# Two modulated transformer layers with feed-forward, grouped attention and gated delta rule

A Trainium2 kernel in raw Bass, and a series of changes to it. Each change is traced through the code, then its result is given.

The kernel runs two layers, each a feed-forward block, a mixing block that joins grouped softmax attention to a two-direction gated delta rule, and a second feed-forward block. The sync engine streams weights into the eight slots of `WS` and the bias and norm rows through `mod_rows`, and Pool streams the modulation weights through `ADA`. PE does the matmuls and transposes into the eight PSUM banks, ACT does the table functions and part of the PSUM evacuation, and DVE does most of the elementwise work and accumulates the next modulation in `acc`. Every engine runs its own program, and named semaphores whose counts grow through the whole kernel order them; `at(n, per, k)` gives the count for step `k` of trip `n`.

## The inputs

The reference program's inputs, by name, type and shape:

~~~text
x: float32 [1, 256, 1024]
c: float32 [1, 1024]
positions: int32 [1, 256]
w_ada: float32 [2, 1024, 9216]
b_ada: float32 [2, 9216]
norm_pre: float32 [2, 3, 1024]
norm_post: float32 [2, 3, 1024]
ffn_w_in: float32 [2, 2, 1024, 5632]
ffn_w_out: float32 [2, 2, 2816, 1024]
w_in: float32 [2, 1024, 7448]
conv_w: float32 [2, 5, 2304]
a_log: float32 [2, 2, 6]
dt_bias: float32 [2, 2, 6]
dn_norm_w: float32 [2, 128]
w_branch_att: float32 [2, 256, 1024]
w_branch_dn: float32 [2, 768, 1024]
w_out: float32 [2, 1024, 1024]
~~~

## The kernel

This version passes the check below. Parts that the changes do not touch are left out, as marked.

~~~python
from contextlib import ExitStack
import numpy as np
import concourse.bass as bass
from concourse import mybir
F32 = mybir.dt.float32
I32 = mybir.dt.int32
ALU = mybir.AluOpType
ACT = mybir.ActivationFunctionType
AX = mybir.AxisListType
P = 128
D = 1024
S = 256
DEPTH = 2
KC = D // P
TT = S // P
FFN = ((8 * D // 3 + 127) // 128) * 128
FC = FFN // P
UNITS = FC // 2
SUBS = 3
GROUPS = ((128, 1), (512, 4), (2048, 16))
NG = len(GROUPS)
AH, AE = 4, 64
AW = NG * AH * AE
DH, DE = 6, 128
DW = DH * DE
TAPS = 5
# ... lines 27 to 32 left out
N_IN = GD0 + D
EPS = 1e-6
NEG = -1e30
THETA = 10000.0
SD_ANGLE = 3 + 2 * 8
SD_COLS = SD_ANGLE + 3
LEVELS = 7
PAIRS = DH // 2
U_ALL = 15700
TWO_PI = 6.283185307179586
PI1, PI2 = 6.28125, 0.0019350051879882812
PI3 = TWO_PI - PI1 - PI2
ROUND = 12582912.0
FWD, BWD = 0, 1
FIRST = (0, 1)
SECOND = (1, 0)
C_ID = 0
C_INC = C_ID + P
C_AFTER = C_INC + 2 * P
C_LEVEL = C_AFTER + 2 * P
C_MASK = C_LEVEL + LEVELS * 2 * P
C_FREQ = C_MASK + TT * NG * S
C_ALL = C_FREQ + AE // 2
# ... lines 56 to 80 left out
def at(n, per, k):
    return n * per + k
def build(nc, x, c, positions, w_ada, b_ada, norm_pre, norm_post, ffn_w_in, ffn_w_out, w_in, conv_w,
          a_log, dt_bias, dn_norm_w, w_branch_att, w_branch_dn, w_out, table, out):
    with ExitStack() as ctx:
        def sb(name, shape, dt=F32):
            return ctx.enter_context(nc.sbuf_tensor(name, shape, dt))
        def sem(name):
            return ctx.enter_context(nc.semaphore(name))
        PS = ctx.enter_context(nc.psum_tensor("PS", [P, 8, 512], F32))
        def bank(b, n=1):
            return PS[:, b:b + n, :].rearrange("p b c -> p (b c)")
        X = sb("X", [P, TT, D])
        hT = sb("hT", [P, KC, S])
        WS = sb("WS", [P, 8, 2048])
        ADA = sb("ADA", [P, 2, 3 * D // 2])
# ... lines 97 to 101 left out
        CT = sb("CT", [P, C_ALL])
# ... lines 103 to 120 left out
        WBA = WBAf[:, :].rearrange("p (k n) -> p k n", k=KC)
        U = sb("U", [P, U_ALL])
# ... lines 123 to 129 left out
        def carve(n, start=None):
            if start is not None:
                top[0] = start
            a = top[0]
            top[0] += n
            assert top[0] <= U_ALL, top
            return U[:, a:a + n]
# ... lines 137 to 147 left out
        VW = carve(KC * NG * P, 4096).rearrange("p (k n) -> p k n", k=KC)
# ... lines 149 to 151 left out
        QT = carve(NG * S).rearrange("p (g s) -> p g s", g=NG)
        KT = carve(NG * S).rearrange("p (g s) -> p g s", g=NG)
# ... lines 154 to 180 left out
        R = carve(1024).rearrange(four, e=2, d=2, t=2)
        ET = carve(1024).rearrange(four, e=2, d=2, t=2)
        NB = carve(1024).rearrange(four, e=2, d=2, t=2)
        AT = carve(1024).rearrange(four, e=2, d=2, t=2)
# ... lines 185 to 187 left out
        DT = carve(1024).rearrange(four, e=2, d=2, t=2)
        A = carve(1024, 3072).rearrange(four, e=2, d=2, t=2)
        def flat(v):
            return v.rearrange("p e d t n -> p (e d t) n")
# ... lines 192 to 195 left out
        names = ("layer_done sd sa ones_ok pad_ok x_in table_in rows_in pos_in gpost_in ada_land0 ada_land1 bias_in acc_zero ada_step modps mod_ok "
                 "setup_pe setup_dve setup_act ssq_ok rms_ok rr_ok xn_ok xt_ok hT_ok "
                 "in_land0 in_land1 out_land0 out_land1 gu_ok sg_ok act_ok out_ok "
                 "pssq_ok prms_ok prr_ok ptmp_ok x_up qk_land v_land qkv_ok v_ok rot_s qt_ok qte kte "
                 "sc_ok sm_ok nm_ok p_ok pt_ok pte_ok pv_ok rd_ok oa_ok oat_ok oatT_ok "
                 "ba_in ba_ok cf_dve cf_act cumsum_ok "
                 "dn_land dn_ok cb_ok z_ok cv_s si_ok sq_ok ss_ok rs_ok rq_ok kqn_ok tk_ok ktok_ok vtok_ok kk_ok "
                 "cfp_ok R_ok et_ok ete_ok etm_ok nb_ok at_ok nbT_ok d1_s l_a l_A l_b l_DT l_c l_D "
                 "kg_ok kd_ok wu_ok wT_ok vn1_ok s_ok St_ok v2_ok vn2_ok qS_ok qSs_ok o_ok ob_ok oss_ok orms_ok orr_ok "
                 "on_ok og_ok ogT_ok odn_ok fin_land0 fin_land1 fin_ok sgm_ok yT_s fout_ok stored").split()
        s = {n: sem(n) for n in names}
        def rows(w, k0, n0, n):
            return w[k0:k0 + KC * P, n0:n0 + n]
        block = ctx.enter_context(nc.Block())
        @block.sync
        def _(sp):
            def kview(w, n0, n):
                return w[:, bass.ds(n0, n)].rearrange("(k p) n -> p k n", p=P)
            def ffn_in(l, f, u, par):
                for half in range(2):
                    dst = WS[:, 4 * par + half, :].rearrange("p (k n) -> p k n", k=KC)
                    src = kview(ffn_w_in[l, f], u * 256 + half * FFN, 256)
                    sp.dma_start(dst, src).then_inc(s[f"in_land{par}"], 16)
            def ffn_out(l, f, u, par):
                dst = WS[:, 4 * par + 2, :].rearrange("p (c n) -> p c n", c=2)
                src = ffn_w_out[l, f, bass.ds(u * 256, 256), :].rearrange("(c p) n -> p c n", p=P)
                sp.dma_start(dst, src).then_inc(s[f"out_land{par}"], 16)
            def mod_rows(a, l, sub):
                sp.wait_ge(s["acc_zero"], a + 1)
                sp.dma_start(acc[0:1, :], b_ada[bass.ds(l, 1), sub * 3 * D:(sub + 1) * 3 * D]).then_inc(s["bias_in"], 16)
                sp.wait_ge(s["mod_ok"], a)
                sp.dma_start(gpost[:, :], norm_post[bass.ds(l, 1), sub, :].to_broadcast([P, D])
                             ).then_inc(s["gpost_in"], 16)
            def ffn(l, f, a, l_mod, sub):
                n = 2 * l + f
                for u in range(3):
                    if u == 2:
                        mod_rows(a, l_mod, sub)
                        sp.wait_ge(s["gu_ok"], at(n, UNITS, 1))
                    ffn_in(l, f, u, u % 2)
                    if u == 2:
                        sp.wait_ge(s["out_ok"], at(n, UNITS, 1))
                    ffn_out(l, f, u, u % 2)
                with sp.Fori(0, 4) as i:
                    for j in range(2):
                        u = i * 2 + 3 + j
                        sp.wait_ge(s["gu_ok"], at(n, UNITS, i * 2 + 2 + j))
                        ffn_in(l, f, u, (1 + j) % 2)
                        sp.wait_ge(s["out_ok"], at(n, UNITS, i * 2 + 2 + j))
                        ffn_out(l, f, u, (1 + j) % 2)
            def attention(l):
                mod_rows(l * 3 + 2, l, 2)
                sp.wait_ge(s["out_ok"], at(l, 2 * UNITS, UNITS))
                sp.dma_start(WBA, kview(w_in[l], B0, 24)).then_inc(s["ba_in"], 16)
                sp.dma_start(alogb, a_log.rearrange("l d h -> l (d h)")[bass.ds(l, 1), :].to_broadcast([P, 12])
                             ).then_inc(s["ba_in"], 16)
                sp.dma_start(dtbb, dt_bias.rearrange("l d h -> l (d h)")[bass.ds(l, 1), :].to_broadcast([P, 12])
                             ).then_inc(s["ba_in"], 16)
                sp.dma_start(nw, dn_norm_w[bass.ds(l, 1), :].to_broadcast([P, P])).then_inc(s["ba_in"], 16)
                for jj in range(2):
                    if jj == 1:
                        sp.wait_ge(s["qkv_ok"], at(l, 8, 4))
                    for g in range(NG):
                        dst = WS[:, 4 + g, :].rearrange("p (k w n) -> p k w n", k=KC, w=2)
                        for w, off in ((0, Q0), (1, K0)):
                            src = kview(w_in[l], jj * P + off + g * AH * AE, P)
                            sp.dma_start(dst[:, :, w, :], src).then_inc(s["qk_land"], 16)
                    for g in range(NG):
                        src = kview(w_in[l], jj * P + V0 + g * AH * AE, P)
                        sp.dma_start(VW[:, :, g * P:(g + 1) * P], src).then_inc(s["v_land"], 16)
            def delta(l):
                def load(pp):
                    for y in range(4):
                        dst = WS[:, y, :].rearrange("p (k n) -> p k n", k=KC)
                        src = kview(w_in[l], pp * 256 + DN0 + y * DW, 256)
                        sp.dma_start(dst, src).then_inc(s["dn_land"], 16)
                load(0)
                with sp.Fori(1, PAIRS) as pp:
                    sp.wait_ge(s["dn_ok"], at(l * PAIRS + pp, 4, 0))
                    load(pp)
            def final(l):
                for v in range(4):
                    p = v % 2
                    if v == 0:
                        sp.wait_ge(s["dn_ok"], at(l, PAIRS * 4, PAIRS * 4))
                    elif v == 1:
                        sp.wait_ge(s["qkv_ok"], at(l, 8, 8))
                    else:
                        sp.wait_ge(s["fout_ok"], at(l, 4, v - 1))
                    for k, n0 in enumerate((GA0, GD0)):
                        dst = WS[:, 4 * p + k, :].rearrange("p (k n) -> p k n", k=KC)
                        sp.dma_start(dst, kview(w_in[l], v * 256 + n0, 256)).then_inc(s[f"fin_land{p}"], 16)
                    dst = WS[:, 4 * p + 2, :].rearrange("p (k n) -> p k n", k=KC)
                    sp.dma_start(dst[:, 0:2], kview(w_branch_att[l], v * 256, 256)).then_inc(s[f"fin_land{p}"], 16)
                    sp.dma_start(dst[:, 2:8], kview(w_branch_dn[l], v * 256, 256)).then_inc(s[f"fin_land{p}"], 16)
                    dst = WS[:, 4 * p + 3, :].rearrange("p (c n) -> p c n", c=2)
                    src = w_out[l, v * 256:v * 256 + 256, :].rearrange("(c p) n -> p c n", p=P)
                    sp.dma_start(dst, src).then_inc(s[f"fin_land{p}"], 16)
            sp.dma_start(CT[:, :], table).then_inc(s["table_in"], 16)
            sp.dma_start(rowsb[0:48, :], norm_pre.rearrange("l s (k p) -> (l s k) p", p=P)).then_inc(s["rows_in"], 16)
            sp.dma_start(rowsb[48:56, :], c.rearrange("b (k p) -> (b k) p", p=P)).then_inc(s["rows_in"], 16)
            for l in range(DEPTH):
                sp.dma_start(cvrows[0:90, l, :], conv_w[l].rearrange("a (k p) -> (a k) p", p=P)).then_inc(s["rows_in"], 16)
            with nc.allow_non_contiguous_dma(reason="256 positions, once"):
                sp.dma_start(posi[:, :], positions.rearrange("b (t p) -> p (b t)", p=P)).then_inc(s["pos_in"], 16)
            mod_rows(0, 0, 0)
            sp.dma_start(X[:, :, :], x.rearrange("b (t p) d -> p (b t) d", p=P)).then_inc(s["x_in"], 16)
            with sp.Fori(0, DEPTH) as l:
                sp.wait_ge(s["layer_done"], l + 1)
                ffn(l, 0, l * 3 + 1, l, 1)
                attention(l)
                delta(l)
                final(l)
                sp.wait_ge(s["fout_ok"], at(l, 4, 4))
                ffn(l, 1, l * 3 + 3, l * -1 + 1, 0)
            sp.wait_ge(s["x_up"], DEPTH * SUBS * TT)
            sp.dma_start(out.rearrange("b (t p) d -> p (b t) d", p=P), X[:, :, :]).then_inc(s["stored"], 16)
            sp.wait_ge(s["stored"], 16)
        @block.gpsimd
        def _(pool):
            def ada(a, l, sub):
                pool.wait_ge(s["ada_step"], at(a, 2 * KC, 0))
                for k in range(2 * KC):
                    if k >= 2:
                        pool.wait_ge(s["ada_step"], at(a, 2 * KC, k - 1))
                    n0 = sub * 3 * D + (k % 2) * (3 * D // 2)
                    pool.dma_start(ADA[:, k % 2, :], w_ada[l, k // 2 * P:(k // 2 + 1) * P, n0:n0 + 3 * D // 2]
                                   ).then_inc(s[f"ada_land{k % 2}"], 16)
            def pair(n):
                pool.wait_ge(s["cfp_ok"], at(n, 2, 2))
                for e in range(2):
                    g = cf[:, 1].rearrange("p t d e -> p d t e")[:, :, :, e:e + 1].to_broadcast([P, 2, TT, P])
                    nc.gpsimd.tensor_tensor(R[:, e], inc.rearrange("p d (o n) -> p d o n", o=1).to_broadcast([P, 2, TT, P]),
                                            g, ALU.mult).then_inc(s["R_ok"], 1)
                for e in range(2):
                    pool.wait_ge(s["ete_ok"], at(n, 2, e + 1))
                    for d in range(2):
                        nc.gpsimd.tensor_tensor(ET[:, e, d, :, :], ET[:, e, d, :, :],
                                                inc[:, d:d + 1, :].to_broadcast([P, TT, P]), ALU.mult
                                                ).then_inc(s["etm_ok"], 1)
            ada(0, 0, 0)
            with pool.Fori(0, DEPTH) as l:
                ada(l * 3 + 1, l, 1)
                pool.wait_ge(s["hT_ok"], at(l * 3 + 1, KC, KC))
                ada(l * 3 + 2, l, 2)
                with pool.Fori(0, PAIRS) as pp:
                    pair(l * PAIRS + pp)
                ada(l * 3 + 3, l * -1 + 1, 0)
        @block.tensor
        def _(pe):
            mm = nc.tensor.matmul
            tr = nc.tensor.transpose
            def mod_sums(a, sub):
                pe.wait_ge(s["ada_step"], at(a, 2 * KC, 2 * KC))
                for j in range(2 * KC):
                    mm(PS[:, 0, j:j + 1], acc[:, j * P:(j + 1) * P], ones[:, 0:1], start=True, stop=True)
                for h in range(2):
                    last = mm(PS[:, 1 + h, :], ones[:, :], acc[:, 2 * D + h * 512:2 * D + (h + 1) * 512],
                              start=True, stop=True)
                last.then_inc(s["modps"], 1)
            def norm(m):
                pe.wait_ge(s["mod_ok"], m + 1)
                for t in range(TT):
                    pe.wait_ge(s["xn_ok"], at(m, TT, t + 1))
                    for k in range(KC):
                        last = tr(PS[:, k // 2, (k % 2) * S + t * P:(k % 2) * S + (t + 1) * P],
                                  xn[:, t, k * P:(k + 1) * P], ident)
                    last.then_inc(s["xt_ok"], 1)
# ... lines 364 to 387 left out
                into_hidden(n, 1, 0, 1)
                out_of_hidden(n, 0, 0, 0, first=True)
                into_hidden(n, 2, 1, 0)
                out_of_hidden(n, 1, 0, 1)
                with pe.Fori(0, 4) as i:
                    into_hidden(n, i * 2 + 3, i + 1, 1)
                    out_of_hidden(n, i * 2 + 2, i + 1, 0)
                    into_hidden(n, i * 2 + 4, i + 2, 0)
                    out_of_hidden(n, i * 2 + 3, i + 1, 1)
                out_of_hidden(n, UNITS - 1, 5, 0, final=True)
            def attention(l):
                with pe.Fori(0, 2) as jj:
                    n = l * 2 + jj
                    pe.wait_ge(s["hT_ok"], at(l * 3 + 1, KC, KC))
                    pe.wait_ge(s["qk_land"], at(n, 96, 96))
                    for g in range(NG):
                        w = WS[:, 4 + g, :].rearrange("p (k n) -> p k n", k=KC)
                        for t in range(TT):
                            for kc in range(KC):
                                last = mm(PS[:, 2 * t + g // 2, (g % 2) * 256:(g % 2) * 256 + 256],
                                          hT[:, kc, t * P:(t + 1) * P], w[:, kc, :],
                                          start=(kc == 0), stop=(kc == KC - 1))
                        last.then_inc(s["qkv_ok"], 1)
                    pe.wait_ge(s["v_land"], at(n, 48, 48))
                    for t in range(TT):
                        for kc in range(KC):
                            last = mm(PS[:, 4 + t, 0:NG * P], hT[:, kc, t * P:(t + 1) * P], VW[:, kc, :],
                                      start=(kc == 0), stop=(kc == KC - 1))
                    last.then_inc(s["qkv_ok"], 1)
                    pe.wait_ge(s["rot_s"], at(n, 4, 4))
                    for w, b in ((0, 6), (1, 0)):
                        to = bank(b, 2)
                        for g in range(NG):
                            for t in range(TT):
# ... lines 422 to 427 left out
                    def scores(i):
                        hh, q = i // 2, i % 2
                        if i >= 2:
                            pe.wait_ge(s["sm_ok"], at(n, 4, i - 1))
                        for g in range(NG):
                            last = mm(PS[:, 2 + 2 * (i % 2) + g // 2, (g % 2) * S:(g % 2) * S + S],
                                      QT[hh * AE:(hh + 1) * AE, g, q * P:(q + 1) * P],
                                      KT[hh * AE:(hh + 1) * AE, g, :], start=True, stop=True)
                        last.then_inc(s["sc_ok"], 1)
                    def turn(i):
                        pe.wait_ge(s["p_ok"], at(n, 4, i + 1))
                        if i >= 1:
                            pe.wait_ge(s["pte_ok"], at(n, 4, i))
                        to = bank(6, 2)
                        for j in range(2 * NG):
                            last = tr(to[:, j * P:(j + 1) * P], sm[:, i % 2, j * P:(j + 1) * P], ident)
                        last.then_inc(s["pt_ok"], 1)
                    def values(i):
                        hh = i // 2
                        pe.wait_ge(s["pte_ok"], at(n, 4, i + 1))
                        if i >= 2:
                            pe.wait_ge(s["oa_ok"], at(n, 4, i - 1))
                        for j in range(2 * NG):
                            g, kt = j // 2, j % 2
                            last = mm(PS[:, i % 2, i * AE:(i + 1) * AE], prT[:, i % 2, j * P:(j + 1) * P],
                                      vat[:, kt, g * P + hh * AE:g * P + (hh + 1) * AE],
                                      start=(j == 0), stop=(j == 2 * NG - 1))
                        last.then_inc(s["pv_ok"], 1)
                    scores(0)
                    scores(1)
# ... lines 458 to 466 left out
                    values(3)
                    pe.wait_ge(s["oa_ok"], at(n, 4, 4))
                for q in range(2):
                    for c in range(2):
# ... lines 471 to 485 left out
            def pair(l, pp):
# ... lines 487 to 529 left out
                def at4(b, e, d, t):
                    return PS[:, b + e, (2 * d + t) * P:(2 * d + t + 1) * P]
# ... lines 532 to 565 left out
                def one(b, e, d):
                    return PS[:, b, (2 * e + d) * P:(2 * e + d + 1) * P]
# ... lines 568 to 579 left out
                pe.wait_ge(s["St_ok"], n + 1)
                pe.wait_ge(s["wT_ok"], n + 1)
                for e, d in both:
                    mm(one(5, e, d), DT[:, e, d, SECOND[d], :], vtok[:, e, SECOND[d], :], start=True, stop=False)
                    last = mm(one(5, e, d), wT[:, 2 * e + d, :], St[:, 2 * e + d, :], start=False, stop=True)
                last.then_inc(s["v2_ok"], 1)
                for e, d in both:
                    t = SECOND[d]
# ... lines 588 to 602 left out
            def final(l):
                def gates(v):
# ... lines 605 to 610 left out
                    for b in range(2):
                        w = WS[:, 4 * p + b, :].rearrange("p (k n) -> p k n", k=KC)
                        for c in range(2):
                            for kc in range(KC):
                                last = mm(PS[:, b, c * S:(c + 1) * S], w[:, kc, c * P:(c + 1) * P], hT[:, kc, :],
                                          start=(kc == 0), stop=(kc == KC - 1))
                    last.then_inc(s["fin_ok"], 1)
                    w = WS[:, 4 * p + 2, :].rearrange("p (k n) -> p k n", k=KC)
                    for c in range(2):
# ... lines 620 to 622 left out
                        for k in range(DH):
                            last = mm(PS[:, 3, c * S:(c + 1) * S], w[:, 2 + k, c * P:(c + 1) * P], odnT[:, k, :],
                                      start=(k == 0), stop=(k == DH - 1))
                    last.then_inc(s["fin_ok"], 1)
                def product(v):
                    p = v % 2
                    pe.wait_ge(s["yT_s"], at(l, 12, 3 * v + 3))
                    for c in range(2):
                        for t in range(TT):
                            for h in range(2):
                                last = mm(PS[:, 4 + 2 * t + h, :], yT[:, p, c, t * P:(t + 1) * P],
                                          WS[:, 4 * p + 3, c * D + h * 512:c * D + (h + 1) * 512],
                                          start=(v == 0 and c == 0), stop=(v == 3 and c == 1))
                    last.then_inc(s["fout_ok"], 1)
                for v in range(4):
                    gates(v)
# ... lines 639 to 664 left out
        def _(act_):
            fn = nc.scalar.activation
            def roots(src, m, done_sq, done_rms):
                for t in range(TT):
                    fn(junk[:, t, :], src(t), ACT.Square, accum_out=ssq[:, t:t + 1]).then_inc(s[done_sq], 1)
                act_.wait_ge(s[done_sq], at(m, TT, TT))
                fn(rms[:, :], ssq[:, :], ACT.Sqrt, bias=eps[:, 0:1], scale=1.0 / D).then_inc(s[done_rms], 1)
            def norm(m):
                roots(lambda t: X[:, t, :], m, "ssq_ok", "rms_ok")
                act_.wait_ge(s["xt_ok"], at(m, TT, TT))
                for k in (2, 3, 6, 7):
                    fn(hT[:, k, :], PS[:, k // 2, (k % 2) * S:(k % 2) * S + S], ACT.Identity,
                       bias=modB[:, k:k + 1], scale=modA[:, k:k + 1]).then_inc(s["hT_ok"], 1)
            def silu_unit(n, u, par):
                act_.wait_ge(s["gu_ok"], at(n, UNITS, u + 1))
                if not isinstance(u, int) or u >= 2:
                    act_.wait_ge(s["act_ok"], at(n, UNITS, u - 1))
                fn(sg[:, par, :], PS[:, 2 * par, :], ACT.Silu).then_inc(s["sg_ok"], 1)
            def ffn(n, m):
                for u in range(3):
                    silu_unit(n, u, u % 2)
                with act_.Fori(0, 4) as i:
                    silu_unit(n, i * 2 + 3, 1)
                    silu_unit(n, i * 2 + 4, 0)
                act_.wait_ge(s["out_ok"], at(n, UNITS, UNITS))
                roots(lambda t: bank(4 + 2 * t, 2), m, "pssq_ok", "prms_ok")
                act_.wait_ge(s["x_up"], at(m, TT, TT))
            def attention(l):
                with act_.Fori(0, 2) as jj:
                    n = l * 2 + jj
                    act_.wait_ge(s["qkv_ok"], at(n, 4, 4))
                    fn(vat[:, :, :], PS[:, 4:6, 0:NG * P], ACT.Copy).then_inc(s["v_ok"], 1)
                    act_.wait_ge(s["qt_ok"], at(n, 2, 1))
                    fn(QT.rearrange("p g s -> p (g s)"), bank(6, 2)[:, 0:NG * S], ACT.Copy).then_inc(s["qte"], 1)
                    def soft(i):
                        act_.wait_ge(s["nm_ok"], at(n, 4, i + 1))
                        fn(sm[:, i % 2, :], sm[:, i % 2, :], ACT.Exp, bias=nmx[:, i:i + 1],
                           accum_out=den[:, i:i + 1]).then_inc(s["p_ok"], 1)
                    def turned(i):
                        act_.wait_ge(s["pt_ok"], at(n, 4, i + 1))
                        if i >= 2:
                            act_.wait_ge(s["pv_ok"], at(n, 4, i - 1))
                        fn(prT[:, i % 2, :], bank(6, 2)[:, 0:768], ACT.Copy).then_inc(s["pte_ok"], 1)
                    soft(0)
                    for i in range(1, 4):
                        soft(i)
                        turned(i - 1)
                    turned(3)
                act_.wait_ge(s["oat_ok"], l + 1)
                fn(oattT[:, :, :].rearrange("p c s -> p (c s)"), PS[:, 1, :], ACT.Copy).then_inc(s["oatT_ok"], 1)
            def coefficients(l):
                act_.wait_ge(s["ba_ok"], l + 1)
                ba = PS[:, 7, 0:48].rearrange("p (t n) -> p t n", t=2)
                fn(raw[:, :, 0:12], ba[:, :, 0:12], ACT.Exp, scale=-1.0).then_inc(s["cf_act"], 1)
                fn(ea, alogb, ACT.Exp).then_inc(s["cf_act"], 1)
                act_.wait_ge(s["cf_dve"], at(l, 5, 3))
                fn(ta, al, ACT.Abs).then_inc(s["cf_act"], 1)
                act_.wait_ge(s["cf_act"], at(l, 7, 3))
                fn(ta, ta, ACT.Exp, scale=-1.0).then_inc(s["cf_act"], 1)
                act_.wait_ge(s["cf_act"], at(l, 7, 4))
                fn(ta, ta, ACT.Ln, bias=ones[:, 0:1]).then_inc(s["cf_act"], 1)
                act_.wait_ge(s["cumsum_ok"], l + 1)
                for w in range(2):
                    fn(coef[:, 2 + w].rearrange("p t d h -> p d t h"),
                       PS[:, 6, w * 24:(w + 1) * 24].rearrange("p (d t h) -> p d t h", d=2, t=2),
                       ACT.Exp).then_inc(s["cf_act"], 1)
            def pair(l, pp):
                n = l * PAIRS + pp
                for y in range(3):
                    act_.wait_ge(s["dn_ok"], at(n, 4, y + 1))
                    fn(cb[:, 2 * y:2 * y + 2, 2:2 + S], PS[:, y, :].rearrange("p (e s) -> p e s", e=2),
                       ACT.Copy).then_inc(s["cb_ok"], 1)
                act_.wait_ge(s["dn_ok"], at(n, 4, 4))
                fn(zs.rearrange("p t n -> p (t n)"), PS[:, 3, :], ACT.Silu).then_inc(s["z_ok"], 1)
                for y in range(3):
                    act_.wait_ge(s["cv_s"], at(n, 30, 10 * (y + 1)))
                    fn(qs[:, 2 * y:2 * y + 2, :], qs[:, 2 * y:2 * y + 2, :], ACT.Silu).then_inc(s["si_ok"], 1)
                act_.wait_ge(s["si_ok"], at(n, 3, 2))
                fn(sq, qs[:, 0:4, :].rearrange("p i s -> p (i s)"), ACT.Square).then_inc(s["sq_ok"], 1)
                act_.wait_ge(s["ss_ok"], n + 1)
                fn(rs, bank(4, 2), ACT.Sqrt, bias=eps[:, 0:1]).then_inc(s["rs_ok"], 1)
                for e in range(2):
                    act_.wait_ge(s["et_ok"], at(n, 2, e + 1))
                    fn(ET[:, e].rearrange("p d t n -> p (d t n)"), PS[:, e, :], ACT.Exp).then_inc(s["ete_ok"], 1)
                act_.wait_ge(s["tk_ok"], n + 1)
                fn(ktok.rearrange("p e t n -> p (e t n)"), PS[:, 6, :], ACT.Copy).then_inc(s["ktok_ok"], 1)
                with act_.Fori(0, LEVELS - 2) as v:
                    for e in range(2):
                        act_.wait_ge(s["l_c"], n * 2 * (LEVELS - 2) + 2 * v + e + 1)
                        fn(Dm[:, e].rearrange("p d t n -> p (d t n)"), PS[:, 6 + e, :], ACT.Copy).then_inc(s["l_D"], 1)
                act_.wait_ge(s["wu_ok"], at(n, 2, 2))
                fn(wT.rearrange("p j n -> p (j n)"), PS[:, 2, :], ACT.Copy).then_inc(s["wT_ok"], 1)
                act_.wait_ge(s["s_ok"], n + 1)
                fn(St.rearrange("p j n -> p (j n)"), PS[:, 4, :], ACT.Copy).then_inc(s["St_ok"], 1)
                act_.wait_ge(s["qS_ok"], n + 1)
                for e in range(2):
                    for t in range(TT):
                        d = SECOND.index(t)
                        last = fn(qS[:, 2 * e + t, :], PS[:, 6, (2 * e + t) * P:(2 * e + t + 1) * P], ACT.Copy,
                                  scale=cf[:, 2, t, d, e:e + 1])
                last.then_inc(s["qSs_ok"], 1)
                act_.wait_ge(s["ob_ok"], n + 1)
                for j in range(4):
                    last = fn(qS[:, j, :], ob[:, j, :], ACT.Square, accum_out=oss[:, j:j + 1])
                last.then_inc(s["oss_ok"], 1)
                act_.wait_ge(s["oss_ok"], n + 1)
                fn(orms, oss, ACT.Sqrt, bias=eps[:, 0:1], scale=1.0 / DE).then_inc(s["orms_ok"], 1)
                act_.wait_ge(s["ogT_ok"], n + 1)
                fn(odnT[:, bass.ds(pp * 2, 2), :], PS[:, 2, :].rearrange("p (e s) -> p e s", e=2),
                   ACT.Copy).then_inc(s["odn_ok"], 1)
            def final(l, m):
                for v in range(4):
                    act_.wait_ge(s["fin_ok"], at(l, 8, 2 * v + 1))
                    if v >= 1:
                        act_.wait_ge(s["yT_s"], at(l, 12, 3 * v - 1))
                    fn(sgm, bank(0, 2), ACT.Sigmoid).then_inc(s["sgm_ok"], 1)
                act_.wait_ge(s["fout_ok"], at(l, 4, 4))
                roots(lambda t: bank(4 + 2 * t, 2), m, "pssq_ok", "prms_ok")
                act_.wait_ge(s["x_up"], at(m, TT, TT))
            act_.wait_ge(s["sd"], SD_ANGLE)
# ... lines 785 to 800 left out
        def _(dve):
            v = nc.vector
            def ada_block(a, kc, half):
                dve.wait_ge(s[f"ada_land{half}"], (a * KC + kc + 1) * 16)
                if not (isinstance(kc, int) and kc == 0 and half == 0):
                    dve.wait_ge(s["ada_step"], a * 2 * KC + kc * 2 + half)
                cols_ = slice(half * (3 * D // 2), (half + 1) * (3 * D // 2))
                v.scalar_tensor_tensor(acc[:, cols_], ADA[:, half, :],
                                       ccol[:, kc:kc + 1] if isinstance(kc, int) else ccol[:, bass.ds(kc, 1)],
                                       acc[:, cols_], ALU.mult, ALU.add).then_inc(s["ada_step"], 1)
# ... lines 811 to 822 left out
            def norm(m):
                dve.wait_ge(s["rms_ok"], m + 1)
                v.reciprocal(rr[:, :], rms[:, :]).then_inc(s["rr_ok"], 1)
                dve.wait_ge(s["rr_ok"], m + 1)
                for t in range(TT):
                    v.tensor_scalar(xn[:, t, :], X[:, t, :], rr[:, t:t + 1], None, ALU.mult).then_inc(s["xn_ok"], 1)
                dve.wait_ge(s["xt_ok"], at(m, TT, TT))
                for k in (0, 1, 4, 5):
                    v.tensor_scalar(hT[:, k, :], PS[:, k // 2, (k % 2) * S:(k % 2) * S + S], modA[:, k:k + 1],
                                    modB[:, k:k + 1], ALU.mult, ALU.add).then_inc(s["hT_ok"], 1)
            def post(m):
                dve.wait_ge(s["prms_ok"], m + 1)
                v.reciprocal(rr[:, :], rms[:, :]).then_inc(s["prr_ok"], 1)
                dve.wait_ge(s["prr_ok"], m + 1)
                for t in range(TT):
# ... lines 838 to 843 left out
            def hidden(n, u, par):
                dve.wait_ge(s["sg_ok"], at(n, UNITS, u + 1))
                if not isinstance(u, int) or u >= 2:
                    dve.wait_ge(s["out_ok"], at(n, UNITS, u - 1))
                v.tensor_tensor(act[:, par, :], sg[:, par, :], PS[:, 2 * par + 1, :], ALU.mult
                                ).then_inc(s["act_ok"], 1)
            def ffn(n, a):
                for u in range(3):
                    hidden(n, u, u % 2)
                with dve.Fori(0, 4) as i:
                    for j in range(2):
                        dve.wait_ge(s["bias_in"], (a + 1) * 16)
                        for half in range(2):
                            ada_block(a, i * 2 + j, half)
                        hidden(n, i * 2 + 3 + j, 1 - j)
            def attention(l, a):
                with dve.Fori(0, 2) as jj:
                    n = l * 2 + jj
                    dve.wait_ge(s["bias_in"], (a + 1) * 16)
                    for j in range(KC // 2):
                        for half in range(2):
                            ada_block(a, jj * (KC // 2) + j, half)
                    dve.wait_ge(s["qkv_ok"], at(n, 4, 3))
                    for t in range(TT):
                        src = bank(2 * t, 2)[:, 0:768].rearrange("p (h w f) -> p h w f", w=2, f=AE // 2)
                        dst = rot[:, t, :].rearrange("p (h w f) -> p h w f", w=2, f=AE // 2)
                        tmp = [rtmp2[t][:, i, :].rearrange("p (h f) -> p h f", f=AE // 2) for i in range(4)]
                        cos = cs[:, 0, t:t + 1, :].to_broadcast([P, 12, AE // 2])
                        sin = cs[:, 1, t:t + 1, :].to_broadcast([P, 12, AE // 2])
                        v.tensor_tensor(tmp[0], src[:, :, 0, :], cos, ALU.mult)
                        v.tensor_tensor(tmp[1], src[:, :, 1, :], sin, ALU.mult)
                        v.tensor_tensor(tmp[2], src[:, :, 1, :], cos, ALU.mult)
                        v.tensor_tensor(tmp[3], src[:, :, 0, :], sin, ALU.mult).then_inc(s["rot_s"], 1)
                        dve.wait_ge(s["rot_s"], at(n, 4, 2 * t + 1))
                        v.tensor_tensor(dst[:, :, 0, :], tmp[0], tmp[1], ALU.subtract)
                        v.tensor_tensor(dst[:, :, 1, :], tmp[2], tmp[3], ALU.add).then_inc(s["rot_s"], 1)
                    dve.wait_ge(s["qt_ok"], at(n, 2, 2))
                    v.tensor_copy(KT.rearrange("p g s -> p (g s)"), bank(0, 2)[:, 0:NG * S]).then_inc(s["kte"], 1)
                    def masked(i):
                        q = i % 2
                        dve.wait_ge(s["sc_ok"], at(n, 4, i + 1))
                        if i >= 2:
                            dve.wait_ge(s["pt_ok"], at(n, 4, i - 1))
                        v.scalar_tensor_tensor(sm[:, i % 2, :], bank(2 + 2 * (i % 2), 2)[:, 0:768], float(AE) ** -0.5,
                                               amask[:, q, :], ALU.mult, ALU.add).then_inc(s["sm_ok"], 1)
                        dve.wait_ge(s["sm_ok"], at(n, 4, i + 1))
                        v.tensor_reduce(nmx[:, i:i + 1], sm[:, i % 2, :], AX.X, ALU.max, negate=True
                                        ).then_inc(s["nm_ok"], 1)
                    def divided(i):
                        hh, q = i // 2, i % 2
                        dve.wait_ge(s["pv_ok"], at(n, 4, i + 1))
                        v.reciprocal(rden[:, i:i + 1], den[:, i:i + 1]).then_inc(s["rd_ok"], 1)
                        dve.wait_ge(s["rd_ok"], at(n, 4, i + 1))
                        v.tensor_scalar(oatt[:, q, bass.ds(jj * P + hh * AE, AE)], PS[:, i % 2, i * AE:(i + 1) * AE],
                                        rden[:, i:i + 1], None, ALU.mult).then_inc(s["oa_ok"], 1)
                    masked(0)
                    masked(1)
                    masked(2)
                    divided(0)
                    masked(3)
                    divided(1)
                    divided(2)
                    divided(3)
            def coefficients(l):
# ... lines 908 to 910 left out
                dve.wait_ge(s["cf_dve"], at(l, 5, 1))
                v.reciprocal(coef[:, 0].rearrange("p t d h -> p t (d h)"), raw[:, :, 0:12]).then_inc(s["cf_dve"], 1)
                ba = PS[:, 7, 0:48].rearrange("p (t n) -> p t n", t=2)
                v.tensor_tensor(al, ba[:, :, 12:24], dtbb.rearrange("p (o n) -> p o n", o=1).to_broadcast([P, 2, 12]),
# ... lines 915 to 921 left out
            def over_tiles(mask):
                return mask.rearrange("p d (o n) -> p d o n", o=1).to_broadcast([P, 2, TT, P])
            def pair(l, pp):
# ... lines 925 to 934 left out
                v.memset(cb[:, :, S + 2:S + 4], 0.0).then_inc(s["pad_ok"], 1)
                dve.wait_ge(s["pad_ok"], n + 1)
                dve.wait_ge(s["cfp_ok"], at(n, 2, 2))
                for y in range(3):
                    dve.wait_ge(s["cb_ok"], at(n, 3, y + 1))
                    for a in range(TAPS):
                        for e in range(2):
                            i = 2 * y + e
                            if a == 0:
                                v.tensor_scalar(qs[:, i, :], cb[:, i, 0:S], cwp[:, 0, i:i + 1], None, ALU.mult
                                                ).then_inc(s["cv_s"], 1)
                                continue
                            dve.wait_ge(s["cv_s"], at(n, 30, 10 * y + 2 * (a - 1) + e + 1))
                            v.scalar_tensor_tensor(qs[:, i, :], cb[:, i, a:a + S], cwp[:, a, i:i + 1], qs[:, i, :],
                                                   ALU.mult, ALU.add).then_inc(s["cv_s"], 1)
                dve.wait_ge(s["rs_ok"], n + 1)
                v.reciprocal(rs, rs).then_inc(s["rq_ok"], 1)
                dve.wait_ge(s["rq_ok"], n + 1)
                for i in range(4):
                    e, w = i % 2, 1 - i // 2
                    v.scalar_tensor_tensor(kqn[:, e, :, w, :], qs[:, i, :].rearrange("p (t n) -> p t n", t=TT),
                                           float(DE) ** -0.5 if w else 1.0,
                                           rs[:, i * S:(i + 1) * S].rearrange("p (t n) -> p t n", t=TT),
                                           ALU.mult, ALU.mult).then_inc(s["kqn_ok"], 1)
                dve.wait_ge(s["tk_ok"], n + 1)
                v.tensor_copy(vtok.rearrange("p e t n -> p (e t n)"), PS[:, 7, :]).then_inc(s["vtok_ok"], 1)
                for e in range(2):
                    dve.wait_ge(s["kk_ok"], at(n, 2, e + 1))
                    dve.wait_ge(s["etm_ok"], at(n, 4, 2 * e + 2))
                    for d in range(2):
                        for t in range(TT):
                            v.scalar_tensor_tensor(NB[:, e, d, t, :], PS[:, 4 + e, t * 256:t * 256 + P],
                                                   cf[:, 0, t, d, e:e + 1], ET[:, e, d, t, :], ALU.mult, ALU.mult
# ... lines 968 to 1013 left out
                for e in range(2):
                    for d in range(2):
                        t = FIRST[d]
                        v.tensor_scalar(vn[:, e, d, t, :], PS[:, 3, (2 * e + d) * P:(2 * e + d + 1) * P],
                                        cf[:, 0, t, d, e:e + 1], None, ALU.mult).then_inc(s["vn1_ok"], 1)
                dve.wait_ge(s["v2_ok"], n + 1)
                for e in range(2):
                    for d in range(2):
# ... lines 1022 to 1028 left out
                dve.wait_ge(s["orms_ok"], n + 1)
                v.reciprocal(orr, orms).then_inc(s["orr_ok"], 1)
                dve.wait_ge(s["orr_ok"], n + 1)
                dve.wait_ge(s["ob_ok"], n + 1)
# ... lines 1033 to 1039 left out
            def final(l):
                for u in range(4):
                    dve.wait_ge(s["sgm_ok"], at(l, 4, u + 1))
                    dve.wait_ge(s["fin_ok"], at(l, 8, 2 * u + 2))
                    if u >= 1:
                        dve.wait_ge(s["yT_s"], at(l, 12, 3 * u))
# ... lines 1046 to 1048 left out
                    if u >= 2:
                        dve.wait_ge(s["fout_ok"], at(l, 4, u - 1))
                    v.tensor_tensor(yT[:, u % 2].rearrange("p c s -> p (c s)"), m1, m2, ALU.add
                                    ).then_inc(s["yT_s"], 1)
            made = [0]
            def link(instruction):
                made[0] += 1
                instruction.then_inc(s["sd"], 1)
                dve.wait_ge(s["sd"], made[0])
            v.memset(ones[:, :], 1.0).then_inc(s["layer_done"], 1)
            v.memset(acc[:, :], 0.0).then_inc(s["acc_zero"], 1)
            v.memset(eps[:, :], EPS).then_inc(s["setup_dve"], 1)
            dve.wait_ge(s["setup_dve"], 1)
            dve.wait_ge(s["pos_in"], 16)
# ... lines 1063 to 1067 left out
            W = TT * AE // 2
# ... lines 1069 to 1108 left out
_INS = ['x', 'c', 'positions', 'w_ada', 'b_ada', 'norm_pre', 'norm_post', 'ffn_w_in', 'ffn_w_out', 'w_in', 'conv_w',
        'a_log', 'dt_bias', 'dn_norm_w', 'w_branch_att', 'w_branch_dn', 'w_out']
def kernel(**inputs):
# ... lines 1112 to 1116 left out
    for name, a in given:
        arrays[f"in_{name}"] = a
        args.append(nc.dram_tensor(f"in_{name}", a.shape, mybir.dt.from_np(a.dtype), kind="ExternalInput").ap())
    out = nc.dram_tensor("out_x", (1, S, D), F32, kind="ExternalOutput").ap()
# ... lines 1121 to 1123 left out
~~~

## The check

Each version is built for the chip and then run in the instruction-level simulator with its race detector on. The run must end, and the outputs must be finite and agree with the reference within bounds. A version can fail by a data race (a PSUM bank conflict among them), a semaphore race, a deadlock, NaN or inf, wrong values, a read of memory that it has not written, or a refusal by the build. The simulator fills memory that was never written with NaN and refuses most reads of bytes that still belong to an earlier tile.

## Change 1, to the kernel above

~~~diff
--- before.py
+++ after.py
@@ -244,7 +244,6 @@
                         sp.wait_ge(s["out_ok"], at(n, UNITS, i * 2 + 2 + j))
                         ffn_out(l, f, u, (1 + j) % 2)
             def attention(l):
-                mod_rows(l * 3 + 2, l, 2)
                 sp.wait_ge(s["out_ok"], at(l, 2 * UNITS, UNITS))
                 sp.dma_start(WBA, kview(w_in[l], B0, 24)).then_inc(s["ba_in"], 16)
                 sp.dma_start(alogb, a_log.rearrange("l d h -> l (d h)")[bass.ds(l, 1), :].to_broadcast([P, 12])
@@ -264,6 +263,7 @@
                         src = kview(w_in[l], jj * P + V0 + g * AH * AE, P)
                         sp.dma_start(VW[:, :, g * P:(g + 1) * P], src).then_inc(s["v_land"], 16)
             def delta(l):
+                mod_rows(l * 3 + 2, l, 2)
                 def load(pp):
                     for y in range(4):
                         dst = WS[:, y, :].rearrange("p (k n) -> p k n", k=KC)
@@ -281,13 +281,15 @@
                     elif v == 1:
                         sp.wait_ge(s["qkv_ok"], at(l, 8, 8))
                     else:
-                        sp.wait_ge(s["fout_ok"], at(l, 4, v - 1))
+                        sp.wait_ge(s["fin_ok"], at(l, 8, 2 * (v - 1)))
                     for k, n0 in enumerate((GA0, GD0)):
                         dst = WS[:, 4 * p + k, :].rearrange("p (k n) -> p k n", k=KC)
                         sp.dma_start(dst, kview(w_in[l], v * 256 + n0, 256)).then_inc(s[f"fin_land{p}"], 16)
                     dst = WS[:, 4 * p + 2, :].rearrange("p (k n) -> p k n", k=KC)
                     sp.dma_start(dst[:, 0:2], kview(w_branch_att[l], v * 256, 256)).then_inc(s[f"fin_land{p}"], 16)
                     sp.dma_start(dst[:, 2:8], kview(w_branch_dn[l], v * 256, 256)).then_inc(s[f"fin_land{p}"], 16)
+                    if v >= 2:
+                        sp.wait_ge(s["fout_ok"], at(l, 4, v - 1))
                     dst = WS[:, 4 * p + 3, :].rearrange("p (c n) -> p c n", c=2)
                     src = w_out[l, v * 256:v * 256 + 256, :].rearrange("(c p) n -> p c n", p=P)
                     sp.dma_start(dst, src).then_inc(s[f"fin_land{p}"], 16)
@@ -742,7 +744,9 @@
                 act_.wait_ge(s["si_ok"], at(n, 3, 2))
                 fn(sq, qs[:, 0:4, :].rearrange("p i s -> p (i s)"), ACT.Square).then_inc(s["sq_ok"], 1)
                 act_.wait_ge(s["ss_ok"], n + 1)
-                fn(rs, bank(4, 2), ACT.Sqrt, bias=eps[:, 0:1]).then_inc(s["rs_ok"], 1)
+                fn(rs, bank(4, 2), ACT.Ln, bias=eps[:, 0:1]).then_inc(s["rs_ok"], 1)
+                act_.wait_ge(s["rs_ok"], at(n, 2, 1))
+                fn(rs, rs, ACT.Exp, scale=-0.5).then_inc(s["rs_ok"], 1)
                 for e in range(2):
                     act_.wait_ge(s["et_ok"], at(n, 2, e + 1))
                     fn(ET[:, e].rearrange("p d t n -> p (d t n)"), PS[:, e, :], ACT.Exp).then_inc(s["ete_ok"], 1)
@@ -947,9 +951,7 @@
                             dve.wait_ge(s["cv_s"], at(n, 30, 10 * y + 2 * (a - 1) + e + 1))
                             v.scalar_tensor_tensor(qs[:, i, :], cb[:, i, a:a + S], cwp[:, a, i:i + 1], qs[:, i, :],
                                                    ALU.mult, ALU.add).then_inc(s["cv_s"], 1)
-                dve.wait_ge(s["rs_ok"], n + 1)
-                v.reciprocal(rs, rs).then_inc(s["rq_ok"], 1)
-                dve.wait_ge(s["rq_ok"], n + 1)
+                dve.wait_ge(s["rs_ok"], at(n, 2, 2))
                 for i in range(4):
                     e, w = i % 2, 1 - i // 2
                     v.scalar_tensor_tensor(kqn[:, e, :, w, :], qs[:, i, :].rearrange("p (t n) -> p t n", t=TT),
~~~

The change moves the `mod_rows` call from `attention` to `delta`, splits the reload wait in `final` between `fin_ok` and `fout_ok`, and computes `rs` with Ln and Exp instead of Sqrt and `reciprocal`. Two things are to be checked: whether `bias_in` reaches the count DVE's `attention` awaits without a circular wait, and whether `fin_ok` at `2 * (v - 1)` covers every read of the `WS` slots being reloaded.

Each `mod_rows` adds 16 to `bias_in`. The calls before this one leave it at `16 * (3l + 2)`, and DVE's `attention`, at `a = 3l + 2`, awaits `16 * (3l + 3)`. The call now stands behind `sp.wait_ge(s["qkv_ok"], at(l, 8, 4))`. PE makes those four increments in trip `jj` = 0, ahead of its `rot_s` wait, from 96 of `qk_land` and 48 of `v_land` issued earlier. They need nothing from DVE's `attention`, and the call's own waits on `acc_zero` and `mod_ok` pass in the kernel above before any load of `attention` is issued, so no circle forms.

`gates(v)` raises `fin_ok` once after slots `4 * p` and `4 * p + 1`, and once after `4 * p + 2`. The Trainium skill ("TensorE: Matmul & The Clock Gate") states that matmuls complete in program order, so `2 * (v - 1)` closes every read of `gates(v - 2)`. Slot `4 * p + 3` is read by `product(v - 2)`, and its load still waits on `fout_ok`.

For `rs`, Ln brings `rs_ok` to `2n + 1`, which Exp awaits, and Exp brings it to `2n + 2`, which DVE awaits. `exp(-0.5 * ln(x + eps))` is the reciprocal root.

Verdict: it passes the check.

Result: the version passed the check.

## Change 2, on top of change 1

~~~diff
--- before.py
+++ after.py
@@ -263,7 +263,6 @@
                         src = kview(w_in[l], jj * P + V0 + g * AH * AE, P)
                         sp.dma_start(VW[:, :, g * P:(g + 1) * P], src).then_inc(s["v_land"], 16)
             def delta(l):
-                mod_rows(l * 3 + 2, l, 2)
                 def load(pp):
                     for y in range(4):
                         dst = WS[:, y, :].rearrange("p (k n) -> p k n", k=KC)
~~~

The change deletes the call `mod_rows(l * 3 + 2, l, 2)` at the head of `delta` in the sync engine's program. Two things are to be checked: whether `bias_in` reaches the `(a + 1) * 16` that DVE's `attention` waits for, and whether `acc[0:1, :]` and `gpost` hold the rows of the third sub-block when they are used.

In layer 0 `mod_rows(0, 0, 0)` brings `bias_in` to 16, and the call inside `ffn(l, 0, l * 3 + 1, l, 1)` brings it to 32. DVE's `attention` works on `a` = 2, the step that Pool's `ada(l * 3 + 2, l, 2)` feeds, and awaits `(a + 1) * 16` = 48. The only call left in the layer is in `ffn(l, 1, l * 3 + 3, l * -1 + 1, 0)`, which the sync engine reaches after `attention`, `delta` and `final`.

DVE stops at that wait, ahead of its rotations, so `rot_s` stays at 0. PE finishes the four `qkv_ok` increments of trip 0 and stops at `pe.wait_ge(s["rot_s"], at(n, 4, 4))`. The sync engine passes `qkv_ok` at 4, issues `load(0)`, and stops in `delta` at `dn_ok` >= 4, a PE count. Behind it `final` also awaits `qkv_ok` at 8, which needs PE's trip 1. The circle is closed.

At the second place, `acc[0:1, :]` and `gpost` never receive the rows of sub-block 2. That would spoil values, but the hang comes first.

Verdict: it deadlocks.

Result: the version deadlocked.

~~~text
DeadlockException: Deadlock detected!
simulate(): machine quiescent with 30 timeline(s) still parked — deadlock:
  core 0 I-1619: parked on DeviceAcquire { device: Engine { engine: PE, component: WAIT_STAGE }, role: OTHER, parts: DeviceParts { mask: 65535, mode: 0 } }
  core 0 I-1619: parked on SemWait { wait: SyncWait { sync_type: semaphore, id: 143, ant_name: Some("rot_s"), wait_mode: sem_ge_reg, wait_value: None, wait_reg: Some("PE_tmp_1616") }, receive_overhead_ns: 29 }
  core 0 I-1620: parked on DeviceAcquire { device: Engine { engine: PE, component: WAIT_STAGE }, role: OTHER, parts: DeviceParts { mask: 65535, mode: 0 } }
  core 0 I-1621: parked on DeviceAcquire { device: Engine { engine: PE, component: WAIT_STAGE }, role: OTHER, parts: DeviceParts { mask: 65535, mode: 0 } }
[cut]
~~~

## Change 3, to the kernel above

~~~diff
--- before.py
+++ after.py
@@ -323,6 +323,8 @@
                                    ).then_inc(s[f"ada_land{k % 2}"], 16)
             def pair(n):
                 pool.wait_ge(s["cfp_ok"], at(n, 2, 2))
+                pool.wait_ge(s["wT_ok"], n)
+                pool.wait_ge(s["v2_ok"], n)
                 for e in range(2):
                     g = cf[:, 1].rearrange("p t d e -> p d t e")[:, :, :, e:e + 1].to_broadcast([P, 2, TT, P])
                     nc.gpsimd.tensor_tensor(R[:, e], inc.rearrange("p d (o n) -> p d o n", o=1).to_broadcast([P, 2, TT, P]),
@@ -400,6 +402,8 @@
                     n = l * 2 + jj
                     pe.wait_ge(s["hT_ok"], at(l * 3 + 1, KC, KC))
                     pe.wait_ge(s["qk_land"], at(n, 96, 96))
+                    pe.wait_ge(s["pv_ok"], at(n, 4, 0))
+                    pe.wait_ge(s["oa_ok"], at(n, 4, 0))
                     for g in range(NG):
                         w = WS[:, 4 + g, :].rearrange("p (k n) -> p k n", k=KC)
                         for t in range(TT):
~~~

The change adds waits on `wT_ok` and `v2_ok` at the start of Pool's `pair`, and waits on `pv_ok` and `oa_ok` at the start of each iteration of PE's `attention`. Two things are to be checked: whether `wT_ok` and `v2_ok` reach `n` without Pool's work for pair `n`, and whether `pv_ok` and `oa_ok` reach `at(n, 4, 0)` from earlier iterations alone.

ACT raises `wT_ok` once per pair, at the copy into `wT`, and PE raises `v2_ok` once per pair, after its own wait on `wT_ok` at `n + 1`. A count of `n` therefore belongs to pairs 0 to `n - 1`. Pool's share of pair `n - 1`, two `R_ok` and four `etm_ok` increments, stands ahead of pair `n` in Pool's program, so it is issued before the new waits. DVE also awaits `v2_ok` for pair `n - 1` inside its own `pair`. For `n` = 0 both waits ask for 0. No work of Pool on pair `n` is needed.

In PE's `attention` each trip raises `pv_ok` four times, once per `values(i)`, and DVE raises `oa_ok` four times, once per `divided(i)`. `at(n, 4, 0)` is `4n`, the total of trips 0 to `n - 1`. The preceding trip already ends with `pe.wait_ge(s["oa_ok"], at(n, 4, 4))`, which for trip `n - 1` is the same `4n`. Each `divided(i)` awaits `pv_ok` first, so that count is there too. Both waits hold on arrival.

Verdict: it passes the check.

Result: the version passed the check.

## Change 4, on top of change 1

~~~diff
--- before.py
+++ after.py
@@ -281,7 +281,7 @@
                     elif v == 1:
                         sp.wait_ge(s["qkv_ok"], at(l, 8, 8))
                     else:
-                        sp.wait_ge(s["fin_ok"], at(l, 8, 2 * (v - 1)))
+                        sp.wait_ge(s["fout_ok"], at(l, 4, v - 1))
                     for k, n0 in enumerate((GA0, GD0)):
                         dst = WS[:, 4 * p + k, :].rearrange("p (k n) -> p k n", k=KC)
                         sp.dma_start(dst, kview(w_in[l], v * 256 + n0, 256)).then_inc(s[f"fin_land{p}"], 16)
~~~

The change makes the first wait for `v >= 2` in the sync engine's `final` use `fout_ok` at `at(l, 4, v - 1)` instead of `fin_ok`. Two things are to be checked: whether that `fout_ok` count implies `gates(v - 2)` has finished reading `WS` slots `4 * p` to `4 * p + 2`, and whether PE can reach that count without loads queued behind the wait.

`product(v - 2)` raises `fout_ok` to `4l + v - 1`, and it first waits for `yT_s` at `12l + 3(v - 2) + 3`. The last of those increments is DVE's add into `yT` for `u = v - 2`. DVE issues it behind `dve.wait_ge(s["fin_ok"], at(l, 8, 2 * u + 2))`, which is `8l + 2(v - 1)`, the very count that the replaced wait named. `gates(v - 2)` makes its second `fin_ok` increment on the last matmul that reads slot `4 * p + 2`, and the Trainium skill ("PSUM — Partial Sum Buffer") states that matmuls complete in program order and that an increment attached to one fires on its completion. Slots `4 * p` to `4 * p + 2` are fully read.

Trips `v - 2` and `v - 1` issue all ten of their loads, 80 on each of `fin_land0` and `fin_land1`, ahead of this wait. `product(v - 2)` reads slot `4 * p + 3` from trip `v - 2`. The kernel above holds all five loads of trip `v` behind this same line and count, and PE's program is the same there, so PE needs none of them. The later `fout_ok` wait finds its count present.

Verdict: it passes the check.

Result: the version passed the check.
